# A change to a kernel

A Trainium2 kernel in Tile. Each change is traced through the code before it is run; then its result is given, and at the end why.

## The inputs

From the reference program:

~~~python
D_MODEL = 1024
BATCH = 1
SEQ = 512
DEPTH = 2
CHUNK = 64
N_EVEN = (DEPTH + 1) // 2
N_ODD = DEPTH // 2
EPS = 1e-6
POOL_WINDOWS = (2, 4, 8, 16)
POOL_GROUP = D_MODEL // 8
POOL_WIDTH = POOL_GROUP * len(POOL_WINDOWS)
SC_WIDTH = D_MODEL // 2
SC_GROUPS = 8
CONV_WIDTH = 3
AB_IN = POOL_WIDTH + 3 * SC_WIDTH
AB_OUT = POOL_WIDTH + SC_WIDTH
GLA_HEADS = 4
GLA_DK = D_MODEL // 2
GLA_DV = D_MODEL
GLA_HK = GLA_DK // GLA_HEADS
GLA_HV = GLA_DV // GLA_HEADS
GLA_RANK = 16
GLA_TAU = 16.0
GLA_IN = 2 * GLA_DK + 2 * GLA_DV + GLA_RANK
D_FF = 2816
kernel_name = "hybrid_pool_shortconv_gla_convffn"
_drawn_inputs = setup_inputs
def setup_inputs(seed: int = 0) -> dict:
    key = jax.random.key(seed)
    ks = jax.random.split(key, 24)
    nrm = jax.random.normal
    f = jnp.float32
    return {
        "x": nrm(ks[0], (BATCH, SEQ, D_MODEL), f),
        "mix_norm": 1.0 + 0.02 * nrm(ks[1], (DEPTH, D_MODEL), f),
        "ffn_norm": 1.0 + 0.02 * nrm(ks[2], (DEPTH, D_MODEL), f),
        "ab_w_in": nrm(ks[3], (N_EVEN, D_MODEL, AB_IN), f) * D_MODEL ** -0.5,
        "pool_w": nrm(ks[4], (N_EVEN, len(POOL_WINDOWS), POOL_GROUP, POOL_GROUP), f) * POOL_GROUP ** -0.5,
        "pool_b": 0.02 * nrm(ks[5], (N_EVEN, POOL_WIDTH), f),
        "pool_scale": 1.0 + 0.02 * nrm(ks[6], (N_EVEN, POOL_WIDTH), f),
        "sc_conv_w": nrm(ks[7], (N_EVEN, CONV_WIDTH, SC_WIDTH), f) * CONV_WIDTH ** -0.5,
        "sc_conv_b": 0.02 * nrm(ks[8], (N_EVEN, SC_WIDTH), f),
        "ab_w_out": nrm(ks[9], (N_EVEN, AB_OUT, D_MODEL), f) * AB_OUT ** -0.5,
        "gla_w_in": nrm(ks[10], (N_ODD, D_MODEL, GLA_IN), f) * D_MODEL ** -0.5,
        "gla_w_g2": nrm(ks[11], (N_ODD, GLA_RANK, GLA_DK), f) * GLA_RANK ** -0.5,
        "gla_b_g": 0.1 * nrm(ks[12], (N_ODD, GLA_DK), f),
        "gla_norm": 1.0 + 0.02 * nrm(ks[13], (N_ODD, GLA_HV), f),
        "gla_w_out": nrm(ks[14], (N_ODD, GLA_DV, D_MODEL), f) * GLA_DV ** -0.5,
        "ffn_w_up": nrm(ks[15], (DEPTH, D_MODEL, 2 * D_FF), f) * D_MODEL ** -0.5,
        "ffn_conv_w": nrm(ks[16], (DEPTH, CONV_WIDTH, D_FF), f) * CONV_WIDTH ** -0.5,
        "ffn_conv_b": 0.02 * nrm(ks[17], (DEPTH, D_FF), f),
        "ffn_w_down": nrm(ks[18], (DEPTH, D_FF, D_MODEL), f) * D_FF ** -0.5,
        "final_norm": 1.0 + 0.02 * nrm(ks[19], (D_MODEL,), f),
    }
def setup_inputs(seed=0):
    import zlib
    import numpy as np
    out = dict(_drawn_inputs(seed))
    spreads = {}
    factors = {'ffn_norm': 2.883,
     'pool_b': 3.753,
     'pool_scale': 4.369,
     'sc_conv_b': 4.108,
     'gla_b_g': 3.266,
     'gla_norm': 6.956,
     'ffn_conv_b': 4.32,
     'final_norm': 2.848}
    for name, (base, spread) in spreads.items():
        noise = np.random.default_rng([zlib.crc32(name.encode()), seed]).standard_normal(out[name].shape)
        drawn = base * np.exp(spread * noise) if base else spread * noise
        out[name] = __import__('jax').numpy.asarray(drawn.astype(out[name].dtype))
    for name, factor in factors.items():
        out[name] = (out[name] * factor).astype(out[name].dtype)
    return out
~~~

## The kernel

This version passes the check below. Parts that the changes do not touch are left out, as marked.

~~~python
from contextlib import ExitStack
import concourse.bass as bass
import concourse.tile as tile
from concourse import mybir
from concourse._compat import with_exitstack
F32 = mybir.dt.float32
F32R = mybir.dt.float32r
I32 = mybir.dt.int32
RSQRT_BITS = float(0x5F3759DF)
AF = mybir.ActivationFunctionType
ALU = mybir.AluOpType
P = 128
T = 512
D = 1024
KD = D // P
DFF = 2816
NF = DFF // P
WINDOWS = (2, 4, 8, 16)
CHUNK = 64
NCH = T // CHUNK
NTT = T // P
HEADS = 4
EPS = 1e-6
VG = 1040
RANK = 16
STACK = 96
VG_COLS = (272, 256, 256, 256)
VG_K = ((3, 3, 2), (4, 4), (4, 4), (4, 4))
WBLK = 1024
WPITCH = WBLK + 64
SKEW = 19
VG_SKEW = 48
NBIG = 41
NSIDE = 8
AHEAD = 1
H = T // 2
HK = KD // 2
QUARTER = HK * P
TILE_ORDER = (0, 4, 1, 5, 2, 6, 3, 7)
UNIT = 1.364
MM = 0.2272
PAIR = 7 * UNIT
PLAIN = 8 * UNIT
NORM = 0.46
PE_AT = {"p1": 0, "p2": 1, "p6": 3, "p5": 5, "p7": 6, "p4": 9, "p3": 11}
LEFT = {
    "p1": ("a1", 0), "p2": ("a1", 1), "p6": ("s2", 0), "p5": ("s31p", 1), "p7": ("s31p", 0), "p4": ("a2", 1),
    "p3": ("a2", 0),
}
DOWN_SEVEN = ("p1", "p2", "p6", "p5", "p7", "p3", "p4")
PE_AT_FIRST = {"p1": 0, "p2": 1, "p3": 2, "p6": 3, "p5": 4, "p7": 7, "p4": 9}
PE_AT_LAST = {"p1": 0, "p2": 1, "p6": 3, "p5": 5, "p7": 6, "p3": 7, "p4": 8}
NPLAIN = NF - KD
DOWN_K = (7, 7)
DOWN_AT = (0, 7)
NDOWN = 6
COLS = {}
_n = 0
for _name, _w in (
    ("mix0", 8), ("mix1", 8), ("ffn0", 8), ("ffn1", 8), ("fin", 8),
    ("pool_b", 4), ("pool_scale", 4), ("sc_w", 12), ("sc_b", 4),
    ("b_g", 4), ("gnorm", 2),
    ("fw0", 66), ("fw1", 66), ("fb0", 22), ("fb1", 22),
):
    COLS[_name] = _n
# ... lines 66 to 72 stand in the diff
    big = ctx.enter_context(tc.tile_pool(name="big", bufs=NBIG))
    wp = ctx.enter_context(tc.tile_pool(name="wp", bufs=3))
    wsp = ctx.enter_context(tc.tile_pool(name="wsp", bufs=4))
    hp = ctx.enter_context(tc.tile_pool(name="hp", bufs=2))
    sp = ctx.enter_context(tc.tile_pool(name="sp", bufs=2))
    ps = ctx.enter_context(tc.tile_pool(name="ps", bufs=8, space=bass.MemoryType.PSUM))
    def slot(dt=F32, name="s"):
        return big.tile([P, T], dt, tag="s", name=name)
    stage = {}
    def open_stage(name, bufs=NSIDE):
        if "stack" in stage:
            stage["stack"].close()
        stage["stack"] = ctx.enter_context(ExitStack())
        stage[name] = stage["stack"].enter_context(tc.tile_pool(name=name, bufs=bufs))
    def side(dt=F32, name="s"):
        return stage["side"].tile([P, T], dt, tag="s", name=name)
    open_stage("side")
    def half(name):
        return hp.tile([P, H], F32, tag="h", name=name)
    def bank(name="ps"):
        return ps.tile([P, T], F32, tag="ps", name=name)
    xall = cp.tile([P, KD * T], F32, tag="x", name="xall")
    x3 = xall.rearrange("p (k t) -> p k t", k=KD)
    x = [xall[:, k * T : (k + 1) * T] for k in range(KD)]
    xh = [cp.tile([P, T], F32R, tag=f"xh{k}", name=f"xh{k}") for k in range(KD)]
    xl = [cp.tile([P, T], F32R, tag=f"xl{k}", name=f"xl{k}") for k in range(KD)]
    colt = cp.tile([P, NCOLS], F32, tag="cols", name="colt")
    def col(name, i=0):
        c = COLS[name] + i
        return colt[:, c : c + 1]
    gains = cp.tile([P, KD], F32, tag="gains", name="gains")
    lead = []
    def lead_load(k0, k1):
        raw = wp.tile([P, WBLK], F32, tag="raw", name="raw_lead")[:, : (k1 - k0) * T]
        for c in (slice(0, 2 * P), slice(2 * P, T)) if k0 == 0 else (slice(0, (k1 - k0) * T),):
            nc.sync.dma_start(raw[:, c], w_lead[:, k0 * T + c.start : k0 * T + c.stop])
        lead.append((raw, k0, k1))
    def x_load(k):
        nc.sync.dma_start(x[k], xT[k * P : (k + 1) * P, :])
    nc.scalar.dma_start(gains, gain0)
    x_load(0)
    lead_load(0, 1)
    lead_load(1, 2)
    x_load(1)
    x_load(2)
    lead_load(2, 4)
    x_load(3)
    x_load(4)
    lead_load(4, 6)
    x_load(5)
    x_load(6)
    lead_load(6, 8)
    x_load(7)
    nc.sync.dma_start(colt, cols)
    cp.tile([P, 32], F32, tag="gap", name="gap")
    ones = cp.tile([P, P], F32, tag="ones", name="ones")
    V.memset(ones, 1.0)
    ones_r = cp.tile([P, P], F32R, tag="ones_r", name="ones_r")
    V.tensor_copy(ones_r, ones)
    warm_in = sp.tile([P, 1], F32, tag="warm", name="warm_in", bufs=1)
    S.activation(warm_in, ones[:, 0:1], AF.Abs_reciprocal_sqrt)
    warm = ps.tile([P, T], F32, tag="ps", name="warm")
    def warm_up(n):
        for i in range(n):
            PE.matmul(warm[:, :P], ones, ones, start=True, stop=True)
    warm_up(8)
    eps_t = cp.tile([P, 1], F32, tag="eps", name="eps_t")
    V.memset(eps_t, EPS)
    half3 = cp.tile([P, 1], F32, tag="half3", name="half3")
    V.memset(half3, 1.5)
    ident = cp.tile([P, P], F32, tag="ident", name="ident")
    G.memset(ident, 1.0)
    G.affine_select(ident, ident, [[-1, P]], ALU.is_equal, 0.0, base=0, channel_multiplier=1)
    inv = cp.tile([P, 16], F32, tag="inv", name="inv")
    for t in range(16):
        G.memset(inv[:, t : t + 1], 1.0 / (t + 1))
    def f32(ap):
        return ap.bitcast(F32)
    def split(hi, lo, src):
        S.activation(hi, src, AF.Copy)
        V.tensor_tensor(lo, src, f32(hi), ALU.subtract)
    def down_blocks():
        yield from ((j, k0, kt) for k0, kt in zip(DOWN_AT, DOWN_K) for j in range(4))
        yield from ((j, k0, kt) for j in range(4, KD) for k0, kt in zip(DOWN_AT, DOWN_K))
    def weight_order():
        for j in range(4):
            for b in (4 + j, 8 + j, j):
                yield w_ab[b], KD, P
        for j in TILE_ORDER:
            yield w_abo[j], KD, P
        for l in range(2):
            for j, k0, kt in down_blocks():
                yield w_dn[l, j, :, k0 * P : (k0 + kt) * P], kt, P, SKEW * (l == 1 and j == KD - 1)
            if l == 0:
                off = 0
                for n, ks in zip(VG_COLS, VG_K):
                    for kt in ks:
                        yield w_vg[:, off : off + kt * n], kt, n, VG_SKEW
                        off += kt * n
                for j in TILE_ORDER:
                    yield w_go[j], KD, P
# ... lines 174 to 178 left out
    def fetch_steps():
        src, kt, n, *skew = next(order)
# ... lines 181 to 183 left out
        raw = wp.tile([P, WBLK], F32, tag="raw", name="raw")[:, :m]
        loads.append(nc.sync.dma_start(raw, src).ins)
        parts = []
        def high():
            parts.append(wsp.tile([P, WPITCH], F32R, tag="hi", name="hi")[:, h0 : h0 + m])
            S.activation(parts[0], raw, AF.Copy)
        def low():
            parts.append(wsp.tile([P, WPITCH], F32R, tag="lo", name="lo")[:, h0 : h0 + m])
            V.tensor_tensor(parts[1], raw, f32(parts[0]), ALU.subtract)
            ready.append([t.rearrange("p (k n) -> p k n", k=kt) for t in parts])
# ... lines 194 to 207 left out
    def after(n, fn):
        pending.append((done[0] + n, fn))
# ... lines 210 to 216 left out
    def accumulate(out, wh, wl, ah, al, first=True, last=True, step=None, cut=0, loose=False):
# ... lines 218 to 222 left out
        for i, (w, a) in enumerate(((wh, ah), (wh, al), (wl, ah))):
            for k in range(n):
                PE.matmul(
                    out, w[:, k, :], a[k], start=first and i == 0 and k == 0, stop=last and i == 2 and k == n - 1,
                    skip_group_check=loose,
# ... lines 228 to 230 left out
    def project(rhs_h, rhs_l, fl, advance=True, cut=0):
        h, l = weights()
        o = bank(fl)
# ... lines 234 to 237 left out
    def pre_split(k, gname):
        done = S.activation(xh[k], x[k], AF.Copy, scale=col(gname, k))
        V.scalar_tensor_tensor(xl[k], x[k], col(gname, k), f32(xh[k]), ALU.mult, ALU.subtract)
        return done.ins
    def square_acc(k, acc, ts=slice(0, T)):
        if k == 0 and ts.start == 0:
            S.activation(acc[:, ts], x[0][:, ts], AF.Square)
            return
        sq = slot(name="sq")
        S.activation(sq[:, ts], x[k][:, ts], AF.Square)
        V.tensor_tensor(acc[:, ts], acc[:, ts], sq[:, ts], ALU.add)
    def rsqrt_small(dst, ssum, n, width, between=None):
        v = sp.tile([P, n], F32, tag=f"v{n}", name="v")
        V.tensor_scalar(v, ssum, 1.0 / width, EPS, ALU.mult, ALU.add)
        y = sp.tile([P, n], F32, tag=f"y{n}", name="y")
        S.activation(y, ssum, AF.Abs_reciprocal_sqrt, bias=eps_t, scale=1.0 / width)
        if between:
            between()
        t = sp.tile([P, n], F32, tag=f"t{n}", name="t")
        V.tensor_tensor(t, y, v, ALU.mult)
        V.scalar_tensor_tensor(t, t, -0.5, y, ALU.mult, ALU.mult)
        V.scalar_tensor_tensor(dst, t, 1.5, y, ALU.add, ALU.mult)
    def norm_wide(acc, width, name="rs"):
# ... lines 261 to 263 left out
        def totals():
            b.append(bank("ss"))
            PE.matmul(b[0], ones_r, ah, start=True, stop=False)
            PE.matmul(b[0], ones_r, al, start=False, stop=True)
        return rs, (
            lambda: S.activation(ah, acc, AF.Copy),
            lambda: V.tensor_tensor(al, acc, f32(ah), ALU.subtract),
            totals,
            lambda: S.activation(y, b[0], AF.Abs_reciprocal_sqrt, bias=eps_t, scale=1.0 / width),
            lambda: S.activation(t, y, AF.Square),
            lambda: V.scalar_tensor_tensor(t, b[0], width * EPS, t, ALU.add, ALU.mult),
            lambda: S.activation(t, t, AF.Identity, bias=half3, scale=-0.5 / width),
            lambda: V.tensor_tensor(rs, t, y, ALU.mult),
        )
    def spread_small(y, n):
        b = bank("bc")[:, : n * P]
        for c in range(n):
            PE.matmul(
                b[:, c * P : (c + 1) * P], y[:, c : c + 1].broadcast_to([P, P]), ident, start=True, stop=True
            )
        return b
    def sums(acc, c0=0, n=NTT):
        b = bank("ss")
        for c in range(n):
            PE.matmul(b[:, c : c + 1], acc[:, (c0 + c) * P : (c0 + c + 1) * P], ones[:, 0:1], start=True, stop=True)
        return b
    def norm_rows(acc, first, second):
        y4 = sp.tile([P, NTT], F32, tag="y4", name="y4")
        rs = slot(name="rs")
        after(first, lambda: rsqrt_small(y4, sums(acc)[:, :NTT], NTT, D))
        after(second, lambda: S.activation(rs, spread_small(y4, NTT), AF.Copy))
        return y4, rs
    def conv_steps(u, wname, bname, j, nj):
        acc = []
        def tap(i):
            if i == 0:
                acc.append(slot(name="cacc"))
                S.activation(acc[0], u, AF.Identity, bias=col(bname, j), scale=col(wname, 2 * nj + j))
            else:
                a = acc[0][:, i:]
                V.scalar_tensor_tensor(a, u[:, : T - i], col(wname, (2 - i) * nj + j), a, ALU.mult, ALU.add)
# ... lines 305 to 313 left out
    lo_t, hi_t = slice(0, H), slice(H, T)
    k1, k2 = range(HK), range(HK, KD)
    def mix_parts(i, gname, minus_gain):
        m = {}
        def scale():
            m["x"] = slot(name="xg")
            S.activation(m["x"], x[i], AF.Copy, scale=col(gname, i))
# ... lines 321 to 326 left out
        def sums():
# ... lines 328 to 330 left out
            gain, minus = col(gname, i + HK), minus_gain[:, i : i + 1]
# ... lines 332 to 334 left out
        def high():
            m["h"] = {}
            for n in (1, 0):
                m["h"][n] = slot(F32R, "th")
                S.activation(m["h"][n], m["t"][n], AF.Copy)
# ... lines 340 to 346 left out
        return scale, first_sum, sums, high, low
    def operands(mixed):
        def of_x(ks, ts):
            return [xh[k][:, ts] for k in ks], [xl[k][:, ts] for k in ks]
        def of_mix(n, ts):
            return [mixed[i][n][0][:, ts] for i in k1], [mixed[i][n][1][:, ts] for i in k1]
# ... lines 353 to 358 left out
    def at(t, fn):
        events.append((t, len(events), fn))
    planned = (mybir.EngineType.PE, mybir.EngineType.DVE, mybir.EngineType.Activation)
    tail = {}
    def run_plan():
        steps = sorted(events, key=lambda e: e[:2])
        events.clear()
        with tc.manual_schedule(engines=set(planned)):
            for n, (_, _, fn) in enumerate(steps):
# ... lines 368 to 380 left out
    def seven_weights(src, base, pool, sums, behind=False, lead=None, later=0.0, begin=(26.0, 20.0, 15.4, 9.7), early=0.0):
        w = {}
        def load_sum():
            s31 = w["s31"] = stage[pool].tile([P, WBLK], F32, tag="sum", name="s31", bufs=sums)
            part = src[:, None, D : D + QUARTER].broadcast_to([P, 2, QUARTER])
            nc.sync.dma_start(s31.rearrange("p (a n) -> p a n", a=2), part)
        def add_sum():
            part = src.rearrange("p (a n) -> p a n", a=4)[:, 0:4:3, :]
            G.dma_start(w["s31"].rearrange("p (a n) -> p a n", a=2), part, accum_op=ALU.add)
        def load_left():
            w["raw", 0] = wp.tile([P, WBLK], F32, tag="raw", name="raw")
            nc.sync.dma_start(w["raw", 0], src[:, :D])
        def load_right():
            w["raw", 1] = wp.tile([P, WBLK], F32, tag="raw", name="raw")
            nc.sync.dma_start(w["raw", 1][:, QUARTER:], src[:, D + QUARTER :])
        def tiles(kind, wide):
            if wide:
                return wsp.tile([P, WPITCH], F32R, tag=kind, name=kind)[:, SKEW : SKEW + WBLK]
            tag, bufs = "s" + kind[0], 2 if pool == "up" else 1
            return stage[pool].tile([P, T + 64], F32R, tag=tag, name=tag, bufs=bufs)[:, SKEW : SKEW + T]
        def high(name, src, wide=True):
            h = tiles("hi", wide)
            S.activation(h, src(), AF.Copy)
            w[name] = (h, src)
        def low(name, wide=True):
            h, src = w[name]
            lo = tiles("lo", wide)
            V.tensor_tensor(lo, src(), f32(h), ALU.subtract)
# ... lines 409 to 416 left out
            V.tensor_tensor(s2, w["raw", 0][:, QUARTER:], s2, ALU.subtract)
# ... lines 418 to 428 left out
        if pool == "up":
            when = (*when[:7], *((2.2, 1.5, 4.4) if lead is not None else (0.4, 1.5, 3.3)))
        if pool == "gla":
            when = (-6.75, -4.35, -2.1, -1.6, -0.9, -0.2, 0.5, 4.4, 1.5, 5.3)
        if lead is not None and lead < 2:
# ... lines 434 to 436 left out
        for n, (t, step) in enumerate(zip(when, steps)):
            at(base + t + ((0, 0, 1.2, 1.2, 0.6, 0.6)[lead or 0] if 3 <= n <= 6 else later if n == 0 else 0.0) - (early if n < 7 else 0.0), step)
        return w
    def seven_product(w, b, ops, name, out, first, ts, only=None, low_last=False):
        if out not in b:
            b[out] = bank("st" + out)
        piece, side = LEFT[name]
        ks = [slice(side * QUARTER + k * P, side * QUARTER + (k + 1) * P) for k in range(HK)]
        h, lo = w[piece]
        ah, al = ops[name]()
        for i in range(3) if only is None else (only,):
            wt, a = ((h, ah), (lo, ah), (h, al))[i] if low_last else ((h, ah), (h, al), (lo, ah))[i]
            for k in range(HK):
                PE.matmul(
                    b[out][:, ts], wt[:, ks[k]], a[k],
                    start=first and i == 0 and k == 0, stop=i == 2 and k == HK - 1,
                    skip_group_check=True,
                )
    def negated(gname, t):
        minus = sp.tile([P, HK], F32, tag="mg", name="minus_gain", bufs=1)
        at(t, lambda: V.tensor_scalar(minus, colt[:, COLS[gname] + HK : COLS[gname] + KD], -1.0, None, ALU.mult))
        return minus
    def mix_out(name, gname, acc, lead, fetched):
# ... lines 460 to 464 left out
        def part(n, ks, first, last):
            if first:
                o[n] = (bank(name), *ready.pop(0))
            out, h, lo = o[n]
            accumulate(out, h[:, ks, :], lo[:, ks, :], y_h[ks], y_l[ks], first, last, loose=True)
        for ks, first in ((slice(0, 6), True), (slice(6, KD), False)):
            for n in range(lead):
                at(t, lambda n=n, ks=ks, first=first: part(n, ks, first, not first))
                t += 3 * (ks.stop - ks.start) * MM
                ends[n] = t
        for n in range(lead, KD):
            at(t, lambda n=n: part(n, slice(0, KD), True, True))
# ... lines 477 to 482 left out
        sq = {}
        def outputs(n, j, e):
            def low():
                V.scalar_tensor_tensor(xl[j], x[j], col(gname, j), f32(xh[j]), ALU.mult, ALU.subtract)
            def square():
                sq[n] = acc if n == 0 else slot(name="sq")
                S.activation(sq[n], x[j], AF.Square)
                if 0 < n < KD - 1 and n != 2:
                    G.dma_start(acc if n % 2 else sq[2], sq[n], accum_op=ALU.add)
            def add_square():
                V.tensor_tensor(acc, acc, sq[2], ALU.add)
                V.tensor_tensor(acc, acc, sq[n], ALU.add)
            at(e + 0.1, lambda: V.tensor_tensor(x[j], o[n][0], x[j], ALU.add))
            at(e + 0.9, lambda: S.activation(xh[j], x[j], AF.Copy, scale=col(gname, j)))
# ... lines 497 to 512 left out
        for n, j in enumerate(TILE_ORDER):
            outputs(n, j, ends[n])
        return mixed
    def ffn(l, acc, mixed, finish, ahead, halves_last=False):
        rs, norm = norm_wide(acc, D)
# ... lines 518 to 531 left out
        def seven(j, base):
            b, q = {}, {}
            w = seven_weights(w_up[l, j], base, "up", 3, j <= 3, j if j < 6 else None, 0.8 if j in (6, 7) else 0.0)
# ... lines 535 to 538 left out
            def keep(dst):
                S.activation(dst, b["x"][:, :H], AF.Copy)
# ... lines 541 to 543 left out
            def keep_p7():
                q["k3"] = half("k3")
# ... lines 546 to 551 left out
            for name, out, first, ts in (
                ("p1", "x", True, lo_t), ("p2", "yz", True, lo_t), ("p6", "x", False, lo_t), ("p5", "yz", False, hi_t),
                ("p7", "x", False, lo_t), ("p4", "x", False, lo_t), ("p3", "yz", False, hi_t),
            ):
# ... lines 556 to 560 left out
                for i in range(3) if j == 0 and name in ("p2", "p3") else (None,):
                    wait = 1.5 * UNIT if (name, i) == ("p2", 2) else (i or 0) * UNIT / 3
                    at(t + wait, lambda a=(name, out, first, ts, i, j == 0 and name in ("p2", "p3")): product(*a))
# ... lines 564 to 568 left out
            after = base + PAIR + (NORM + 1.6 if j == 0 else NORM + 0.5 if j == 1 else 0.0)
            at(after + 4.1, lambda: S.activation(q["u"][:, lo_t], b["x"][:, :H], AF.Copy, scale=-1.0))
            at(after + 4.5, u_scaled)
            conv_at(j, after, q)
            at(after + 10.4, lambda: V.tensor_tensor(q["k"], b["yz"], q["k"], ALU.add))
            if apart:
                hi_k = lambda: q["k"][:, hi_t]
                at(after + 10.5, lambda: V.tensor_tensor(hi_k(), b["w"][:, hi_t], hi_k(), ALU.add))
            at(after + 12.3, lambda: V.tensor_tensor(q["a"], q["k"], q["a"], ALU.mult))
        mh, ml = [], []
        def split_m():
            j = len(mh)
            pool = stage["dn"] if j < NDOWN // 2 else big
            mh.append(pool.tile([P, T], F32R, tag="s", name="mh"))
            ml.append(pool.tile([P, T], F32R, tag="s", name="ml"))
# ... lines 584 to 617 left out
        for t, part in zip((5.9, 6.3, 7.99 * UNIT, 11.5, 12.0, 12.7, 13.4, 14.1), norm):
            at(t, part)
        def gelu_table():
            ready_in = sp.tile([P, 1], F32, tag="warm", name="warm", bufs=1)
            S.activation(ready_in, f32(ones_r)[:, 0:1], AF.Gelu)
# ... lines 623 to 635 left out
        def down(j, k0, kt):
            h, lo = ready.pop(0)
            first = j not in o
            if j not in o:
                o[j] = bank("dn")
            accumulate(o[j], h, lo, mh[k0 : k0 + kt], ml[k0 : k0 + kt], first, k0 + kt == NPLAIN, loose=True)
        def down_half(half, k0, kt):
            if half == 0:
                late[k0] = ready.pop(0)
            h, lo = late[k0]
            ts = slice(half * H, half * H + H)
            if k0 == 0:
                o["half"] = bank("dn")
            accumulate(
                o["half"][:, :H], h, lo,
                [m[:, ts] for m in mh[k0 : k0 + kt]], [m[:, ts] for m in ml[k0 : k0 + kt]],
                k0 == 0, k0 + kt == NPLAIN, step=tick,
            )
        def down_seven(p, base):
            w = seven_weights(w_ds[l, p], base, "dn", 2)
            b, q = {}, {}
            def product(name):
# ... lines 658 to 661 left out
                out, first, ts = {
# ... lines 663 to 666 left out
                seven_product(w, b, ops, name, out, first, ts)
            def keep(tile, ts):
                if tile not in q:
                    q[tile] = slot(name=tile)
                S.activation(q[tile][:, ts], b["x"][:, lo_t], AF.Copy)
            def add_p5(tile):
                V.tensor_tensor(q[tile][:, hi_t], b["z"][:, lo_t], q[tile][:, hi_t], ALU.add)
            for n, name in enumerate(DOWN_SEVEN):
# ... lines 675 to 682 left out
        def add_x(j, out, ts=slice(0, T)):
            V.tensor_tensor(out, out, rs[:, ts], ALU.mult)
            V.tensor_tensor(x[j][:, ts], out, x[j][:, ts], ALU.add)
# ... lines 686 to 735 left out
        if halves_last:
            at(t, lambda: add_x(KD - 1, o["half"][:, :H], lo_t))
# ... lines 738 to 741 left out
            at(t, lambda: add_x(KD - 1, o["half"][:, :H], hi_t))
# ... lines 743 to 748 left out
    acc = slot(name="acc")
    pus = [bank("pu") for g in range(4)]
    parts = {}
    def lead_split(n):
        raw, k0, k1 = lead[n]
        hi = wsp.tile([P, WPITCH], F32R, tag="hi", name="hi_lead")[:, : (k1 - k0) * T]
        lo = wsp.tile([P, WPITCH], F32R, tag="lo", name="lo_lead")[:, : (k1 - k0) * T]
        if n == 0:
            for c in (slice(0, 2 * P), slice(2 * P, T)):
                V.tensor_copy(hi[:, c], raw[:, c])
            for c in (slice(0, 2 * P), slice(2 * P, T)):
# ... lines 760 to 762 left out
        for k in range(k0, k1):
            parts[k] = [t[:, (k - k0) * T : (k - k0 + 1) * T] for t in (hi, lo)]
    def lead_x(k):
        S.activation(xh[k], x[k], AF.Copy, scale=gains[:, k : k + 1])
        V.scalar_tensor_tensor(xl[k], x[k], gains[:, k : k + 1], f32(xh[k]), ALU.mult, ALU.subtract)
    def lead_products(k):
        for i, (w, a) in enumerate(((0, xh), (1, xh), (0, xl))):
            for g in range(4):
                PE.matmul(
# ... lines 772 to 774 left out
    with tc.manual_schedule(engines=set(planned)):
# ... lines 776 to 793 left out
        rs, norm = norm_wide(acc, D)
# ... lines 795 to 797 left out
        first_pc = bank("pc")
# ... lines 799 to 806 left out
    def pool_front(g, win, pu):
# ... lines 808 to 810 left out
        while sh < win:
            nxt = slot(name="pt")
            S.activation(nxt[:, :sh], cur[:, :sh], AF.Copy)
            V.tensor_tensor(nxt[:, sh:], cur[:, sh:], cur[:, : T - sh], ALU.add)
# ... lines 815 to 822 left out
        after(3 + 2 * g, lambda: pool_back(g, ph, pl))
    def pool_back(g, ph, pl):
        o = bank("po")
        PE.matmul(o, pw_h[:, g, :], ph, start=True, stop=False)
        PE.matmul(o, pw_h[:, g, :], pl, start=False, stop=False)
        PE.matmul(o, pw_l[:, g, :], ph, start=False, stop=True)
        ya = slot(name="ya")
        V.tensor_scalar(ya, o, col("pool_b", g), col("pool_scale", g), ALU.add, ALU.mult)
        split(y_h[g], y_l[g], ya)
    pw_raw = wp.tile([P, WBLK], F32, tag="raw", name="raw_pw")[:, : 4 * P]
    pw_h, pw_l = side(F32R, "pwh"), side(F32R, "pwl")
    nc.sync.dma_start(pw_raw, w_pool)
# ... lines 835 to 837 left out
    for g, win in enumerate(WINDOWS):
# ... lines 839 to 850 left out
    acc = slot(name="acc")
# ... lines 852 to 854 left out
    def down_out(j):
        if not total:
            total.append(slot(name="acc"))
# ... lines 858 to 861 left out
    acc = total[0]
# ... lines 863 to 875 left out
    def v_tile(c):
        return slot(name="vt") if c == NTT - 1 else stage["gla"].tile([P, T], F32, tag="v", name="vt", bufs=NSIDE - 2)
    vtok = [[v_tile(c) for _ in range(2)] for c in range(NTT)]
    gl = [sp.tile([P, STACK], F32, tag="gl", name="gl", bufs=4) for _ in range(NTT)]
    for c in range(NTT):
        G.memset(gl[c], 0.0)
    def vcols(c, a, n):
        return vtok[c][a // T][:, a % T : a % T + n]
    y4 = sp.tile([P, NTT], F32, tag="y4", name="y4")
    y4n = sp.tile([P, NTT], F32, tag="y4", name="y4n")
    rs = slot(name="rs")
    g2_raw = slot(name="g2")[:STACK, :]
    nc.sync.dma_start(g2_raw, w_g2)
# ... lines 889 to 893 left out
    def g2_split():
        S.activation(g2, g2_raw, AF.Copy)
        V.tensor_tensor(g2[64:STACK, :], g2_raw[64:STACK, :], f32(g2[64:STACK, :]), ALU.subtract)
    def low_rank():
        gb = bank("glT")
        for c in range(NTT):
            PE.transpose(gb[:STACK, c * P : (c + 1) * P], gl[c], ident)
        S.activation(glT, gb[:STACK, :], AF.Copy)
        V.tensor_tensor(glT[32:64, :], gb[32:64, :], f32(glT[32:64, :]), ALU.subtract)
    def gate_logits(h):
        zb = bank("z")
        PE.matmul(zb, g2[:, h * P : (h + 1) * P], glT, start=True, stop=True)
        heads[h]["z"] = slot(name="z")
        V.tensor_scalar(heads[h]["z"], zb, col("b_g", h), None, ALU.add)
# ... lines 908 to 910 left out
    def log_gate(h):
        e = heads[h]["e"]
        S.activation(e, e, AF.Exp, scale=-1.0)
    def log_gate2(h):
        e = heads[h]["e"]
        S.activation(e, e, AF.Ln, bias=1.0)
# ... lines 917 to 921 left out
    def decays(h):
# ... lines 923 to 925 left out
        V.tensor_tensor(
            ek.rearrange("p (a c) -> p a c", a=NCH),
            b3[:, :, CHUNK - 1 : CHUNK].broadcast_to([P, NCH, CHUNK]),
# ... lines 929 to 931 left out
    def decays2(h):
        enb = heads[h]["enb"] = slot(name="enb")
        S.activation(enb, heads[h]["bc"], AF.Exp, scale=-1.0 / 16.0)
    def decays3(h):
        bc, ek = heads[h].pop("bc"), heads[h]["ek"]
        S.activation(bc, bc, AF.Exp, scale=1.0 / 16.0)
        S.activation(ek, ek, AF.Exp, scale=1.0 / 16.0)
        heads[h]["eb"] = bc
    v_banks = {}
    def v_chunk(b, n, k0, kt):
        if k0 == 0:
            v_banks[b] = [bank(f"vg{c}") for c in range(NTT)]
        o = v_banks[b]
        h, lo = ready.pop(0)
        for c in range(NTT):
            cs = slice(c * P, (c + 1) * P)
            for k in range(kt):
                kk = k0 + k
                PE.matmul(o[c][:, :n], xh[kk][:, cs], h[:, k, :], start=kk == 0, stop=False)
                PE.matmul(o[c][:, :n], xl[kk][:, cs], h[:, k, :], start=False, stop=False)
                PE.matmul(o[c][:, :n], xh[kk][:, cs], lo[:, k, :], start=False, stop=kk == KD - 1)
    def v_out(b, n, c):
        o = v_banks[b][c]
        S.activation(vcols(c, b * 256, 256), o[:, :256], AF.Copy, scale=y4n[:, c : c + 1])
        if n > 256:
            V.tensor_scalar(
                gl[c].rearrange("p (a r) -> p a r", a=3)[:, :, :RANK],
                o[:, None, 256:n].broadcast_to([P, 3, RANK]),
# ... lines 960 to 976 left out
    def keys2(h):
        q = heads[h]
        V.tensor_tensor(pairs(q["kb"], 0), pairs(q["ka"], 0), last_decay(q, 1).broadcast_to(wide), ALU.mult)
        q2 = q["q2"] = slot(name="q2")
        S.activation(pairs(q2, 0), pairs(q["q"], 0), AF.Copy)
        V.tensor_tensor(pairs(q2, 1), pairs(q["q"], 1), last_decay(q, 0).broadcast_to(wide), ALU.mult)
        dec = q["dec"] = sp.tile([P, NTT], F32, tag="dec", name="dec", bufs=4)
        V.tensor_tensor(dec[:, :, None], last_decay(q, 0), last_decay(q, 1), ALU.mult)
    def scores(h):
        q = heads[h]
        ab = q["ab"] = bank("att")
        for p in range(NTT):
            both = slice(p * P, (p + 1) * P)
            PE.matmul(ab[:, both], q["k"][:, both], q["q"][:, both], start=True, stop=True)
        for p in range(NTT):
            both = slice(p * P, (p + 1) * P)
            od = slice(p * P + CHUNK, (p + 1) * P)
            PE.matmul(ab[:, od], q["ka"][:, both], q["q"][:, od], start=True, stop=True)
        tb = q["tb"] = bank("kot")
        for p in range(NTT - 1):
            cs = slice(p * P, (p + 1) * P)
            PE.transpose(tb[:, cs], q["kb"][:, cs], ident)
# ... lines 999 to 1002 left out
    def key_rows(h):
        q = heads[h]
        q["kt"] = slot(name="kt")
        S.activation(q["kt"][:, : T - P], q.pop("tb")[:, : T - P], AF.Copy)
    def kv(h):
        q = heads[h]
        kvb = [bank("kv") for _ in range(2)]
        q["kv"] = [kvb[p // 2][:, (p % 2) * 256 : (p % 2) * 256 + 256] for p in range(NTT - 1)]
        for p in range(NTT - 1):
            PE.matmul(
                q["kv"][p], q["kt"][:, p * P : (p + 1) * P], vcols(p, h * 256, 256), start=True, stop=True
            )
    def states(h):
        q = heads[h]
        two = [slot(name="st") for _ in range(2)]
        st = q["st"] = [None] + [two[p // 2][:, (p % 2) * 256 : (p % 2) * 256 + 256] for p in range(NTT - 1)]
        S.activation(st[1], q["kv"][0], AF.Copy)
        for p in (1, 2):
            V.scalar_tensor_tensor(st[p + 1], st[p], q["dec"][:, p : p + 1], q["kv"][p], ALU.mult, ALU.add)
    def outputs(h):
        q = heads[h]
        att = att_t[h % 2]
        two = [bank("o") for _ in range(2)]
        q["o"] = [two[p // 2][:, p % 2 * 256 : p % 2 * 256 + 256] for p in range(NTT)]
        for p in range(NTT):
            cs = slice(p * P, (p + 1) * P)
            PE.matmul(q["o"][p], att[:, cs], vcols(p, h * 256, 256), start=True, stop=p == 0)
            if p:
                PE.matmul(q["o"][p], q["q2"][:, cs], q["st"][p], start=False, stop=True)
    def out_norm(h, t, root=2.2):
        q = heads[h]
        small = {}
        def squares():
            two = [slot(name="ot") for _ in range(2)]
            q["ot"] = [two[p // 2][:, p % 2 * 256 : p % 2 * 256 + 256] for p in range(NTT)]
            small["s"] = sp.tile([P, NTT], F32, tag="os", name="os")
            for p in range(NTT):
                S.activation(
                    q["ot"][p], q["o"][p], AF.Square, scale=y4[:, p : p + 1], accum_out=small["s"][:, p : p + 1]
                )
        def mean():
            small["v"] = sp.tile([P, NTT], F32, tag="v4", name="v")
            V.tensor_scalar(small["v"], small["s"], 1.0 / 256, EPS, ALU.mult, ALU.add)
        def factor():
            r = sp.tile([P, NTT], F32, tag="t4", name="t")
            y = sp.tile([P, NTT], F32, tag="oy", name="oy")
            f = q["f"] = sp.tile([P, NTT], F32, tag="of", name="of")
# ... lines 1050 to 1055 left out
        def scale():
            for p in range(NTT):
                S.activation(q["ot"][p], q["o"][p], AF.Copy, scale=q["f"][:, p : p + 1])
        at(t, squares)
        at(t + root, mean)
        at(t + root + 0.2, factor)
        at(t + root + 2.2, scale)
    def rows(h):
        q = heads[h]
        q["yt"] = [bank("yt") for _ in range(2)]
        for e in range(2):
            for p in range(NTT):
                PE.transpose(q["yt"][e][:, p * P : (p + 1) * P], q["ot"][p][:, e * P : (e + 1) * P], ident)
    def out_gate(h, e, t, split):
        i = 2 * h + e
        def gate():
            V.scalar_tensor_tensor(sil[i], heads[h]["yt"][e], col("gnorm", e), sil[i], ALU.mult, ALU.mult)
        def high():
            y_h[i] = slot(F32R, "yh")
            S.activation(y_h[i], sil[i], AF.Copy)
# ... lines 1076 to 1081 left out
    def mix_in_plan(i, t):
        scale, _, sums, high, low = mix_parts(i, "mix1", minus_gain)
        def done():
            mixed[i] = low()
        at(t, scale)
# ... lines 1087 to 1103 left out
    for b, (n, ks) in enumerate(zip(VG_COLS, VG_K)):
        k0 = 0
        for i, kt in enumerate(ks):
# ... lines 1107 to 1110 left out
            if b == 0 and i == 1:
                then(0.9, lambda: rsqrt_small(y4, sums(acc)[:, :NTT], NTT, D))
                at(t + 2.0, lambda: V.scalar_tensor_tensor(y4n, y4, -1.0, y4, ALU.mult, ALU.mult))
            if b == 0 and i == 2:
                then(0.9, lambda: S.activation(rs, spread_small(y4, NTT), AF.Copy))
# ... lines 1116 to 1128 left out
    def settle(b, out):
        b[out] = bank("st" + out)
        PE.matmul(b[out][:, : P // 2], ones, ones[:, : P // 2], start=True, stop=True, skip_group_check=True)
    def pair(src, kind, h, between=None, early=0.0, begin=(26.0, 20.0, 15.4, 9.7), calm=None):
        nonlocal t
        w = seven_weights(src[h], t, "gla", 2, begin=[b + (early if i > 1 else 0.0) for i, b in enumerate(begin)], early=early)
# ... lines 1135 to 1137 left out
        def product(name):
            if not pair_ops:
                pair_ops.update(operands(mixed))
            out, first, ts = {
# ... lines 1142 to 1145 left out
            seven_product(w, b, pair_ops, name, out, first, ts)
        def keep(tile, ts):
            if tile not in q:
                q[tile] = slot(name=tile)
            S.activation(q[tile][:, ts], b["x"][:, lo_t], AF.Copy)
# ... lines 1151 to 1165 left out
        for n, name in enumerate(DOWN_SEVEN):
            for step in (between or {}).get(n, ()):
                step()
            if calm == n:
                then(0.22, lambda n=n: settle(b, ("x", "yz")[n]))
            then(UNIT, lambda name=name: product(name))
            ends_at.append(t)
        at(ends_at[0] + 0.1, lambda: keep(left, lo_t))
        at(ends_at[2] + 0.1, lambda: keep(left, hi_t))
        at(ends_at[3] + 0.2, lambda: add_p5(left))
        at(ends_at[4] + 0.1, lambda: keep(right, hi_t))
        at(ends_at[4] + 0.6, lambda: add_p5(right))
        at(t - 0.6, left_sum)
        at(t + 0.1, lambda: keep(right, lo_t))
        if kind == "qk":
            at(t + 0.1, right_done)
        else:
            late = 1.5 if h == 2 else 0.15
            at(t + late, left_scaled)
            at(t + late + 0.65, right_scaled)
            soon = (1.6, 1.6, 2.5, 1.0)[h]
            at(t + soon, lambda: silu(0, left))
            at(t + soon + 0.7, lambda: silu(1, right))
    def head_keys(h, d=0.0):
        at(t + d, lambda: keys(h))
        at(t + d + 2.4, lambda: keys2(h))
    def head_scores(h):
        then(2.1, lambda: scores(h))
        at(t + 0.1, lambda: key_rows(h))
        at(t + 0.1, lambda: masked(h))
    def head_kv(h):
        then(1.3, lambda: kv(h))
        at(t + 0.1, lambda: states(h))
    def head_out(h, root=2.2):
        then(3.0, lambda: outputs(h))
        out_norm(h, t + 0.1, root)
    def head_rows(h):
        then(0.9, lambda: rows(h))
    def gates_of(h, t):
        at(t + 2.0, lambda: decays(h))
        at(t + 1.6, lambda: decays2(h))
        at(t + 5.8, lambda: decays3(h))
    def head_gates(h, d, split):
        for e in range(2):
            out_gate(h, e, t + d + 0.75 * e, split)
    gates_of(0, t - 4.0)
    pair(w_qk, "qk", 0, calm=0)
    head_keys(0, 0.2)
    gates_of(1, t - 4.0)
    at(t + 4.0, lambda: log_gate3(3))
    pair(w_qk, "qk", 1)
    head_keys(1, 0.2)
    gates_of(2, t - 3.0)
    head_scores(0)
    pair(w_qk, "qk", 2, {3: (lambda: head_kv(0),)}, 1.6, (17.5, 12.5, 13.5, 9.0))
    head_keys(2, 0.2)
    gates_of(3, t - 5.0)
    head_out(0, 4.5)
    head_scores(1)
    pair(w_qk, "qk", 3, {3: (lambda: head_kv(1),)}, 4.6)
    head_keys(3, 0.2)
    head_out(1)
    head_scores(2)
    pair(w_r, "r", 0, {3: (lambda: head_kv(2),)}, 4.6)
    head_out(2)
    head_scores(3)
    pair(w_r, "r", 1, {3: (lambda: head_rows(0), lambda: head_kv(3))}, 4.6)
    head_gates(0, -1.0, 1.5)
    head_rows(1)
    head_out(3, 2.6)
    pair(w_r, "r", 2, early=3.4)
    head_gates(1, 4.5, 1.5)
    pair(w_r, "r", 3, {1: (lambda: head_rows(2),), 5: (lambda: head_rows(3),)}, 1.2, (20.0, 14.5, 13.0, 9.0), 1)
    head_gates(2, -5.0, 1.5)
    head_gates(3, 3.0, 1.5)
    for i in range(2):
        block(t - 9.5 + 2.5 * i, t - 6.0 + 3.5 * i, t - 4.8 + 4.0 * i)
    run_plan()
    acc = slot(name="acc")
    open_stage("up")
    ready_in = sp.tile([P, 1], F32, tag="warm", name="warm", bufs=1)
# ... lines 1247 to 1300 stand in the diff
    return w.reshape(k, P, b, n).transpose(2, 1, 0, 3).reshape(b, P, k * n)
def kernel(**inputs):
    import numpy as np
    import concourse.bacc as _bacc
    from concourse.bass_utils import run_bass_kernel_spmd as _run
    a = {k: np.asarray(v) for k, v in inputs.items()}
    def chunks(v):
        return v.reshape(-1, P).T
    cols = np.concatenate(
        [chunks(a["mix_norm"][0]), chunks(a["mix_norm"][1]), chunks(a["ffn_norm"][0]), chunks(a["ffn_norm"][1]),
         chunks(a["final_norm"]), chunks(a["pool_b"][0]), chunks(a["pool_scale"][0]),
         chunks(a["sc_conv_w"][0]), chunks(a["sc_conv_b"][0]), chunks(a["gla_b_g"][0]), chunks(a["gla_norm"][0]),
         chunks(a["ffn_conv_w"][0]), chunks(a["ffn_conv_w"][1]), chunks(a["ffn_conv_b"][0]), chunks(a["ffn_conv_b"][1])],
        axis=1,
    )
    gw = a["gla_w_in"][0]
    vg = np.concatenate([gw[:, 1024:1280], gw[:, 3072:3088], gw[:, 1280:2048]], axis=1).reshape(KD, P, VG)
    parts, c0 = [], 0
    for n, ks in zip(VG_COLS, VG_K):
        k0 = 0
        for kt in ks:
            parts.append(vg[k0 : k0 + kt, :, c0 : c0 + n].transpose(1, 0, 2).reshape(P, kt * n))
            k0 += kt
        c0 += n
    g2 = np.zeros((STACK, T), a["gla_w_g2"].dtype)
    for i in range(3):
        g2[32 * i : 32 * i + RANK] = a["gla_w_g2"][0]
    up = []
    for l in range(2):
        b = _blocks(a["ffn_w_up"][l], P)
        up.append(np.concatenate([b[NF:], b[:NF]], axis=2))
    host = {
        "xT": a["x"][0].T,
        "cols": cols,
        "gain0": chunks(a["mix_norm"][0]),
        "w_lead": a["ab_w_in"][0][:, : 4 * P].reshape(KD, P, 4 * P).transpose(1, 0, 2).reshape(P, KD * 4 * P),
        "w_ab": _blocks(a["ab_w_in"][0][:, 4 * P :], P),
        "w_pool": a["pool_w"][0].transpose(1, 0, 2).reshape(P, 4 * P),
        "w_abo": _blocks(a["ab_w_out"][0], P),
        "w_vg": np.concatenate(parts, axis=1),
        "w_qk": np.concatenate([_blocks(gw[:, :512], P), _blocks(gw[:, 512:1024], P)], axis=2),
        "w_r": _blocks(gw[:, 2048:3072], P).reshape(HEADS, 2, P, D).transpose(0, 2, 1, 3).reshape(HEADS, P, 2 * D),
        "w_g2": g2,
        "w_go": _blocks(a["gla_w_out"][0], P),
        "w_up": np.stack(up),
        "w_dn": np.stack([_blocks(a["ffn_w_down"][l][: NPLAIN * P], P) for l in range(2)]),
        "w_ds": np.stack([
            _blocks(a["ffn_w_down"][l][NPLAIN * P :], P).reshape(KD // 2, 2, P, D).transpose(0, 2, 1, 3).reshape(KD // 2, P, 2 * D)
            for l in range(2)
        ]),
    }
    nc = _bacc.Bacc("TRN2", target_bir_lowering=False, num_devices=1)
    arrays, args = {}, []
    for name, v in host.items():
        v = np.ascontiguousarray(v)
        arrays[f"in_{name}"] = v
        args.append(nc.dram_tensor(f"in_{name}", v.shape, mybir.dt.from_np(v.dtype), kind="ExternalInput").ap())
    for i, (shape, dtype) in enumerate(_OUTS):
        dt = mybir.dt.from_np(np.dtype(dtype))
        args.append(nc.dram_tensor(f"out_{i}", shape, dt, kind="ExternalOutput").ap())
    with tile.TileContext(nc) as tc:
# ... lines 1362 to 1365 stand in the diff
~~~

## The check

Each version is built for the chip and then run in the instruction-level simulator with its race detector on. The run must end, and the outputs must be finite and agree with the reference within bounds. A version can fail by a data race, a semaphore race, a deadlock, NaN or inf, wrong values, a read of memory that it has not written, or a refusal by the build. The simulator fills memory that was never written with NaN and refuses most reads of bytes that still belong to an earlier tile. Tile gives a tile its slot at its first write; tiles of one tag take their slots in the order in which the code first writes them, while other ready work may be reordered; a deadlock over slots is found when the kernel is built. The race detector takes semaphore waits and drains, with what follows from them, as order. Queue order serves between TensorE's matmuls and transposes, except in the row-tile case below; on another engine it does not order a compute instruction's write after an earlier compute instruction's read, whatever the distance. It also counts as data races, when nothing orders them, two engines on one PSUM bank and 32-partition quadrant, reads included; two matmuls from different row tiles of one tiling mode into one bank and quadrant; and two Pool instructions in which different Q7 cores both read or both write the same 16 partitions, the cores being counted from each operand's start partition. A wait on an engine's compute instruction covers its earlier compute instructions. Most reads of SBUF or PSUM bytes last written under another tensor's name are refused, padding included.

## Change 1, to the kernel above

~~~diff
--- before.py
+++ after.py
@@ -66,7 +66,7 @@
     _n += _w
 NCOLS = _n
 @with_exitstack
-def trunk_kernel(ctx, tc, xT, cols, gain0, w_lead, w_ab, w_pool, w_abo, w_vg, w_qk, w_r, w_g2, w_go, w_up, w_dn, w_ds, outT):
+def trunk_kernel(ctx, tc, xT, cols, gain0, w_lead, w_ab, w_pool, w_abo, w_vg, w_qk, w_r, w_g2, w_go, w_up, w_dn, w_ds, out):
     nc = tc.nc
     V, S, G, PE = nc.vector, nc.scalar, nc.gpsimd, nc.tensor
     cp = ctx.enter_context(tc.tile_pool(name="cp", bufs=1))
@@ -1247,54 +1247,78 @@
     tc.keep_in_program_order(S.activation(ready_in, ones[:, 0:1], AF.Abs_reciprocal_sqrt))
     mixed = mix_out("go", "ffn1", acc, 2, 2)
     squares = []
+    first_out = out[0]
+    second_out = out[1].rearrange("(t a) b -> t (a b)", a=KD // 2)
+    tokens = []
     def last(j, half=None):
         if not squares:
             squares.append(slot(name="acc"))
         acc = squares[0]
-        ts = slice(0, T) if half is None else slice(half * 256, half * 256 + 256)
         if half is None:
             square_acc(j, acc)
-            if j < KD - 2:
-                S.activation(x[j], x[j], AF.Copy, scale=col("fin", j))
+            S.activation(x[j], x[j], AF.Copy, scale=col("fin", j))
+            if j == KD - 2:
+                table = sp.tile([P, 1], F32, tag="warm", name="warm", bufs=1)
+                S.activation(table, ones[:, 0:1], AF.Abs_reciprocal_sqrt)
             return
+        ts = slice(half * 256, half * 256 + 256)
         sq = slot(name="sq")[:, :256]
         S.activation(sq, x[j][:, ts], AF.Square)
         y2 = sp.tile([P, 2], F32, tag="y2", name="y2")
-        def one(between=None):
-            b = bank("ss")
-            for i, t in enumerate((acc[:, ts], sq)):
-                for c in range(2):
-                    PE.matmul(
-                        b[:, c : c + 1], t[:, c * P : (c + 1) * P], ones[:, 0:1],
-                        start=i == 0 and c == 0, stop=i == 1, skip_group_check=True,
-                    )
-            rsqrt_small(y2, b[:, :2], 2, D, between)
-        def two():
-            return ts, spread_small(y2, 2)
-        if half:
-            scale_out(*spread[0], (0, 2))
-            one(lambda: scale_out(*spread[0], (4,)))
-            scale_out(*spread[0], (6,))
-            scale_out(*two(), range(0, KD, 2))
-        else:
-            after(2, one)
-            after(4, lambda: spread.append(two()))
-    spread = []
-    def scale_out(ts, b, ks):
+        b = []
+        def part(i, t):
+            if not b:
+                b.append(bank("ss"))
+            for c in range(2):
+                PE.matmul(
+                    b[0][:, c : c + 1], t[:, c * P : (c + 1) * P], ones[:, 0:1],
+                    start=i == 0 and c == 0, stop=i == 1, skip_group_check=True,
+                )
+        def root():
+            rsqrt_small(y2, b[0][:, :2], 2, D)
+        if half == 0:
+            S.activation(x[j][:, ts], x[j][:, ts], AF.Copy, scale=col("fin", j))
+            def both():
+                part(0, acc[:, ts])
+                part(1, sq)
+                root()
+            def spread():
+                tokens.append(spread_small(y2, 2))
+                scale_first((0, 2, 4))
+            after(2, both)
+            after(4, spread)
+            return
+        xf = slot(name="xf")[:, :256]
+        V.tensor_scalar(xf, x[j][:, ts], col("fin", j), None, ALU.mult)
+        scale_first((6,))
+        to = [[bank("to") for e in range(2)] for c in range(2)]
+        def turn(k):
+            for c in range(2):
+                at = ts.start + c * P
+                src = xf[:, c * P : (c + 1) * P] if k == j else x[k][:, at : at + P]
+                PE.transpose(to[c][k // 4][:, k % 4 * P : k % 4 * P + P], src, ident)
+        for k in range(5):
+            turn(k)
+        part(0, acc[:, ts])
+        part(1, sq)
+        for k in range(5, KD):
+            turn(k)
+        root()
+        for c in range(2):
+            res = [slot(name="res") for e in range(2)]
+            S.activation(res[0], to[c][0], AF.Copy, scale=y2[:, c : c + 1])
+            V.tensor_scalar(res[1], to[c][1], y2[:, c : c + 1], None, ALU.mult)
+            for e in range(2):
+                queue = nc.scalar if c and e else nc.sync
+                queue.dma_start(second_out[c * P : (c + 1) * P, e * T : (e + 1) * T], res[e])
+    def scale_first(ks):
+        ts, b = slice(0, 256), tokens[0]
         for k in ks:
             o3 = x3[:, k : k + 2, ts]
-            if k < KD - 2:
-                V.tensor_tensor(o3, o3, b[:, None, :].broadcast_to([P, 2, 256]), ALU.mult)
-            else:
-                for i in range(2):
-                    V.scalar_tensor_tensor(
-                        x[k + i][:, ts], x[k + i][:, ts], col("fin", k + i), b, ALU.mult, ALU.mult
-                    )
-            (nc.scalar if k % 4 and ts.start else nc.sync).dma_start(
-                outT[k * P : (k + 2) * P, ts].rearrange("(a p) t -> p a t", p=P), o3
-            )
+            V.tensor_tensor(o3, o3, b[:, None, :256].broadcast_to([P, 2, 256]), ALU.mult)
+            nc.sync.dma_start(first_out[k * P : (k + 2) * P, :].rearrange("(a p) t -> p a t", p=P), o3)
     ffn(1, acc, mixed, last, 0, True)
-_OUTS = [((D, T), "float32")]
+_OUTS = [((2, D, T // 2), "float32")]
 def _blocks(w, n):
     k = w.shape[0] // P
     b = w.shape[1] // n
@@ -1362,4 +1386,4 @@
         trunk_kernel(tc, *args)
     r = _run(nc, [arrays], core_ids=[0])
     o = r.results[0]["out_0"]
-    return np.ascontiguousarray(o.T)[None]
+    return np.concatenate([o[0].T, o[1].reshape(T // 2, D)])[None]
~~~

### Trace

1. Hunks in order.
   - Signature: `outT` becomes `out`, a DRAM tensor of [2, 1024, 256].
   - `first_out = out[0]` is [1024, 256]. `second_out` is out[1] viewed as `(t a) b -> t (a b)` with a=4.
   - `last(j)` without a half: the fin scaling now covers j = 6 too, and j = 6 adds a `table` tile (sp, tag "warm", bufs=1).
   - Half 0: x[7] low columns are scaled by fin; statistics and spread come through `after`; `scale_first((0,2,4))` follows.
   - Half 1: new `xf` (tag "s"), four "to" banks, 16 transposes, four `res` slots and four stores.
   - `scale_first` replaces `scale_out` and multiplies by the spread only.
   - `_OUTS` and the host's reassembly change.

2. Do the DRAM views agree with the host? out[1] is 1024 rows of 256. Grouping four rows gives t = 256 and a·b = 1024; the strides 256 and 1 merge contiguously. Stores go to rows c·128..+128 and columns e·512..+512: four disjoint rectangles covering [256, 1024]. The host does `o[1].reshape(T // 2, D)`, the same flat order. `o[0].T` is [256, 1024], and concatenating on axis 0 and adding `[None]` gives [1, 512, 1024]. The first-half stores for k = 0, 2, 4, 6 cover 256 rows each, 1024 in all. Every output byte is written once.

3. Is the fin gain applied exactly once? For j = 0..6, `square_acc` reads x[j] and then `S.activation(x[j], x[j], AF.Copy, scale=col("fin", j))` scales all 512 columns. For j = 7, low half, `sq` is taken first and the low columns are scaled afterwards. For the high half, `xf` is x[7] high times fin. `turn(7)` reads `xf` and the other turns read scaled x[k]. `scale_first` no longer multiplies by fin, for k = 6 and 7 either. Each gain lands once, and the squares are taken on unscaled data.

4. Could a DVE or ACT write to x clash with a PE read or a DMA? `scale_first((6,))` writes x3[:, 6:8, 0:256], while the transposes read columns 256..511, so the bytes are disjoint. The stores of `o3` read low columns that are never written again: x[7] low was scaled in half 0, before the spread, and `add_x(KD - 1, o["half"][:, :H], hi_t)` touches high columns only. Where bytes do overlap (ACT scale, then DVE multiply, then DMA), they are accesses through views of the one tile `xall`, whose dependencies Tile turns into semaphore waits.

5. Transposes by hand. k=0, c=0: source x[0][:, 256:384] to to[0][0][:, 0:128]. k=4, c=1: x[4][:, 384:512] to to[1][1][:, 0:128]. k=7, c=1: xf[:, 128:256] to to[1][1][:, 384:512]. The output has tokens on partitions and features k·128 within e·512, matching the store. All are F32 with F32 `ident`, the form `rows` uses. Four transposes share a bank and each may clear the bank's bits; the Trainium skill's PSUM page says such clearing touches bits, not data, and nothing accumulates there. The local `at` inside `turn` shadows the planner only in that function.

6. Statistics. In `part`, i=0, c=0 has start=True and clears the bank. i=0, c=1 has no start, finds clear bits and overwrites column 1. i=1 adds `sq` to both columns. The turns between halves of the work write other banks. `part(0, acc[:, ts])` and `part(1, sq)` are adjacent, so the sum covers eight features. The result [token, 1] matches `y2[:, c : c + 1]` as a per-partition scale for res[e]. `acc` holds j = 0..6 and `sq` holds j = 7, so the norm is complete.

7. Can `rsqrt_small(y2, ..., 2, D)` collide in tag "y2"? Its internal y has tag `f"y{n}"`, which is also "y2", with two slots. First writes run: internal y of half 0, y2 of half 0, internal y of half 1, y2 of half 1. The third takes the slot of the first, whose last reader is the final DVE op of `rsqrt_small` in half 0. The fourth takes the slot of the second, whose readers are the spread matmuls; those stand before half 1, because `tokens[0]` must already exist there. Half 1's pair is the last, and no cycle arises.

8. Is `tokens[0]` present at half 1? The removed code read `spread[0]` as its first act in half 1, filled by `after(4, ...)`; the new code fills `tokens` at the same `after(4, ...)`. The draining lines are left out, but the calls into `last` are unchanged, so the same tick fills it.

9. PSUM slots: eight banks of one tag. At half 1 the live tile is "bc", whose last reader is `scale_first((6,))`, issued before any turn. New ones in first-write order are to[0][0], to[1][0], to[0][1], to[1][1] and "ss": five. With bc and the "half" bank already read by `add_x`, that is seven at most. Every release needed comes from earlier instructions, so even a fixed queue order closes no loop. ACT reads to[c][0] and DVE reads to[c][1], different banks. The "ss" bank is read by DVE and by ACT; Tile's bank tracking serializes that pair.

10. SBUF slots: `xf` and four `res` come from the 41 of "big". Holders at that time (mh, ml, acc, rs, sq) are read by earlier instructions, and the new live set is about nine with acc, rs and sq. The pool does not grow. `table` takes the single "warm" slot, whose earlier tiles have only a write and no later use. It reads `ones`, written at the start.

11. Legality. `V.tensor_scalar(res[1], to[c][1], y2[...])` has one PSUM input and an SBUF pointer scalar. ACT reads PSUM with a [P,1] scale. `scale_first` has one SBUF and one PSUM tensor input. Stores come from SBUF, F32 to F32, on sync or scalar. No Pool instruction is added. All 128 partitions of `xf`, `res` and y2 are written before being read, `xf` over exactly its 256 columns and `res` over 512.

12. Weighing. No fault was found. The riskiest access is the set of transposed banks beside the live spread bank; `scale_first((6,))` before `to` closes it. Remaining doubt lies in unseen lines around the half calls and in the merging `rearrange`. The forecast is that the version passes.

Verdict before the run: it passes the check (chance of passing: 88 in 100).

### Result

The version passed the check.

## Why change 1 passed

A near version deadlocked:

~~~text
DeadlockException: Deadlock detected!
Tile s31_7906 (needed by I-7907, InstDMACopy from kernel.py::386) is waiting for a slot of tag 'sum' of pool 'up' (bufs=3); all of that tag's slots are held by s31_7548, s31_7629, s31_7756.
Tile warm_7866 (needed by I-7867, InstActivation from kernel.py::622) is waiting for a slot of tag 'warm' (without tag= or offset=, a tile's tag is its name) of pool 'sp' (bufs=1); all of that tag's slots are held by warm_7245.
Tile raw_7911 (needed by I-7912, InstDMACopy from kernel.py::392) is waiting for a slot of tag 'raw' (without tag= or offset=, a tile's tag is its name) of pool 'wp' (bufs=3); all of that tag's slots are held by raw_7735, raw_7787, raw_7849.
[cut]
~~~

From that version to this one:

~~~diff
--- before.py
+++ after.py
@@ -1259,5 +1259,6 @@
             S.activation(x[j], x[j], AF.Copy, scale=col("fin", j))
             if j == KD - 2:
-                S.activation(ready_in, ones[:, 0:1], AF.Abs_reciprocal_sqrt)
+                table = sp.tile([P, 1], F32, tag="warm", name="warm", bufs=1)
+                S.activation(table, ones[:, 0:1], AF.Abs_reciprocal_sqrt)
             return
         ts = slice(half * 256, half * 256 + 256)
~~~

The easiest place to break is the single slot of tag "warm" in pool `sp`. Two earlier tiles matter there. `ready_in` is written just before `mix_out("go", ...)`. Inside `ffn`, `gelu_table` makes its own tile with `tag="warm", name="warm", bufs=1` and writes it with the Gelu activation.

The near version wrote `ready_in` again in `last` at j = 6, after the Gelu tile's first write. `ready_in` therefore had to keep the slot until that late write, while the Gelu tile, earlier in the code, needed the same slot. The message shows this: `warm_7866` (I-7867, an activation) waits, and the slot is held by `warm_7245`. The message places I-7867 at kernel.py line 622, the Gelu activation in `gelu_table`. For the holder it prints a name and a number but no line; that `warm_7245` is `ready_in` follows from the repair, which only moves the late write off `ready_in`. The waits on 'sum' and 'raw' are likely downstream of it, since the edit that cured the run touches neither.

This version writes a fresh `table = sp.tile([P, 1], F32, tag="warm", name="warm", bufs=1)`. Each "warm" tile then has one write and no later use, so the slot passes on in code order. That a tile gets its slot at first write is the check's rule; that the slot is freed only after the last access is how Tile releases tiles. The run's message agrees with both.

On a chip. No chip run of this version is shown, and a pass in the simulator leaves that open.

The trace in hindsight. The forecast was right. Step 10 decided it: `table` takes the single "warm" slot, "whose earlier tiles have only a write and no later use". It did not name the Gelu tile in between, and step 12 ranked the transposed banks as riskier.

Step 6 is false in "the sum covers eight features": eight tiles of 128 are summed, 1024 features. Its conclusion stands.

Step 8 rests on left-out lines for when `after` fires, and steps 9 and 10 rest on them for the live banks and slots. The pass settles for the simulator the merging `rearrange`, the presence of `tokens[0]` and the slot counts.

To carry over. When a change adds a write to a tile made earlier under a tag with bufs=1, list every tile of that tag first written in between, helper functions included: the late access keeps the slot from them, whereas a fresh tile of the tag lets it go.
